# A change to a kernel

A Trainium2 kernel in raw Bass. Each change is traced through the code before it is run; then its result is given, and at the end why.

## The inputs

From the reference program:

~~~python
D_MODEL = 1024
BATCH = 1
SEQ = 1024
DEPTH = 1
MEM_LEN = 256
CONV_CH = D_MODEL // 4
CONV_K = 3
DIFF_HEADS = 4
DIFF_QK_DIM = D_MODEL // 16
DIFF_V_DIM = 2 * DIFF_QK_DIM
MEM_HEADS = 4
MEM_HEAD_DIM = D_MODEL // 16
DIFF_QK_TOTAL = DIFF_HEADS * 2 * DIFF_QK_DIM
DIFF_V_TOTAL = DIFF_HEADS * DIFF_V_DIM
MEM_TOTAL = MEM_HEADS * MEM_HEAD_DIM
IN_WIDTH = 3 * CONV_CH + 2 * DIFF_QK_TOTAL + DIFF_V_TOTAL + MEM_TOTAL
MIX_WIDTH = CONV_CH + DIFF_V_TOTAL + MEM_TOTAL
IN_SPLITS = (CONV_CH, 2 * CONV_CH, 3 * CONV_CH,
             3 * CONV_CH + DIFF_QK_TOTAL,
             3 * CONV_CH + 2 * DIFF_QK_TOTAL,
             3 * CONV_CH + 2 * DIFF_QK_TOTAL + DIFF_V_TOTAL)
N_BUCKETS = 32
MAX_DISTANCE = 128
Q_BLOCK = 128
N_EXPERTS = 32
TOP_K = 4
D_EXPERT = D_MODEL
SWIGLU_ALPHA = 1.702
SWIGLU_LIMIT = 7.0
EXPERT_BLOCK = 128
EPS = 1e-5
NEG = -1e30
kernel_name = "hymba_conv_diffattn_mem_moe_block"
_drawn_inputs = setup_inputs
def setup_inputs(seed: int = 0) -> dict:
    key = jax.random.key(seed)
    ks = jax.random.split(key, 20)
    f32 = jnp.float32
    L, D = DEPTH, D_MODEL
    nrm = lambda k, shape, s: jax.random.normal(k, shape, f32) * s
    gain = lambda k, shape: 1.0 + 0.01 * jax.random.normal(k, shape, f32)
    return {
        "x": jax.random.normal(ks[0], (BATCH, SEQ, D), f32),
        "mem": jax.random.normal(ks[1], (BATCH, MEM_LEN, D), f32),
        "rel_bias": nrm(ks[2], (N_BUCKETS, DIFF_HEADS), 0.5),
        "attn_norm_g": gain(ks[3], (L, D)),
        "w_mix_in": nrm(ks[4], (L, D, IN_WIDTH), D ** -0.5),
        "conv_w": nrm(ks[5], (L, CONV_K, CONV_CH), CONV_K ** -0.5),
        "lambda_qk": nrm(ks[6], (L, 4, DIFF_QK_DIM), 0.1),
        "diff_subln_g": gain(ks[7], (L, DIFF_V_DIM)),
        "mem_norm_g": gain(ks[8], (L, D)),
        "w_mem_kv": nrm(ks[9], (L, D, 2 * MEM_TOTAL), D ** -0.5),
        "w_mix_out": nrm(ks[10], (L, MIX_WIDTH, D), MIX_WIDTH ** -0.5),
        "ffn_norm_g": gain(ks[11], (L, D)),
        "router_w": nrm(ks[12], (L, D, N_EXPERTS), D ** -0.5),
        "router_b": nrm(ks[13], (L, N_EXPERTS), 0.01),
        "w_gate_up": nrm(ks[14], (L, N_EXPERTS, D, 2 * D_EXPERT), D ** -0.5),
        "b_gate_up": nrm(ks[15], (L, N_EXPERTS, 2 * D_EXPERT), 0.01),
        "w_down": nrm(ks[16], (L, N_EXPERTS, D_EXPERT, D), D_EXPERT ** -0.5),
        "b_down": nrm(ks[17], (L, N_EXPERTS, D), 0.01),
        "final_norm_g": gain(ks[18], (D,)),
    }
def setup_inputs(seed=0):
    import zlib
    import numpy as np
    out = dict(_drawn_inputs(seed))
    spreads = {}
    factors = {'diff_subln_g': 19.639,
     'mem_norm_g': 23.475,
     'b_gate_up': 34.859,
     'b_down': 118.953,
     'final_norm_g': 193.134,
     'ffn_norm_g': 5.739,
     'router_b': 19.197}
    for name, (base, spread) in spreads.items():
        noise = np.random.default_rng([zlib.crc32(name.encode()), seed]).standard_normal(out[name].shape)
        drawn = base * np.exp(spread * noise) if base else spread * noise
        out[name] = __import__('jax').numpy.asarray(drawn.astype(out[name].dtype))
    for name, factor in factors.items():
        out[name] = (out[name] * factor).astype(out[name].dtype)
    return out
~~~

## The kernel

This version passes the check below. Parts that the changes do not touch are left out, as marked.

~~~python
import math
from contextlib import ExitStack
import numpy as np
import concourse.bass as bass
from concourse import mybir
f32 = mybir.dt.float32
f32r = mybir.dt.float32r
bf16 = mybir.dt.bfloat16
i32 = mybir.dt.int32
u32 = mybir.dt.uint32
ALU = mybir.AluOpType
ACT = mybir.ActivationFunctionType
AX = mybir.AxisListType
P = 128
D = 1024
S = 1024
KD = D // P
NT = S // P
HALF = 512
MEM = 256
HEADS = 4
QK = 64
VD = 128
UW = 256
EXPERTS = 32
# ... lines 26 to 44 left out
SHORT = P // 2
# ... lines 46 to 57 left out
def hymba_kernel(nc, a, out):
    ctx = ExitStack()
    with ctx:
        def sb(name, shape, dt=f32):
# ... lines 62 to 83 left out
        work = sb("work", [P, 6144])
# ... lines 85 to 119 left out
        wk = work[:, :].rearrange("p (s n) -> p s n", n=1024)
# ... lines 121 to 126 left out
        def bias_part(region, at, part, n=1):
# ... lines 128 to 132 left out
        def w_low_part(u):
            at = home(u)
# ... lines 135 to 140 left out
        ident = sb("ident", [P, P])
# ... lines 142 to 150 left out
        sub_g = sb("sub_g", [P, VD])
# ... lines 152 to 155 left out
        picked = ctx.enter_context(nc.sbuf_tensor("picked", [P, 2, P + SHORT], f32r))
        line = wk[0:HEADS, 5, :]
# ... lines 158 to 161 left out
        eps = sb("eps", [P, 1])
# ... lines 163 to 168 left out
        m_sum = sb("m_sum", [P, 2, HEADS])
        m_inv = sb("m_inv", [P, 2, HEADS])
# ... lines 171 to 174 left out
        sq_junk = r_mem[:, 0:VD]
        o_ssq = sb("o_ssq", [P, NT * HEADS])
        o_std = sb("o_std", [P, NT * HEADS])
        o_rs = sb("o_rs", [P, NT * HEADS])
# ... lines 179 to 181 left out
        h2T = wk[:, 5, :].rearrange("p (k t) -> p k t", k=KD)
# ... lines 183 to 199 left out
        blank = wk[:, 5, 0:512].rearrange("p (n two) -> p n two", two=2)
        zeros = wk[:, 5, 512:768]
        iota_p = sb("iota_p", [P, 1])
        iota_pi = sb("iota_pi", [P, 1], i32)
        t32 = wk[0:64, 4, 0:256].rearrange("p (a e) -> p a e", e=EXPERTS)
# ... lines 205 to 210 left out
        nothing = sb("nothing", [1, 1 + BLOCKS, 16])
        ps = ctx.enter_context(nc.psum_tensor("ps", [P, 8, 512], f32))
        names = (
            "ident_made", "consts_made", "vecs_in", "vecT_ps", "vecT_made", "small_in", "mem_bias_in", "line_out",
# ... lines 215 to 221 stand in the diff
            "gain_in", "idx_in", "idx_moved", "idx_kept", "all_added", "pick_made",
            "bias_in", "bias_high", "bias_low", "picked",
            "w_high_made", "w_low_made", "limits_made", "below_made", "rest_made", "sum_made", "w_used", "up_read", "sig_made", "silu_made", "a_made",
            "a_turned", "a_high", "a_low", "y_made", "pe_item", "act_item", "dve_item",
# ... lines 226 to 278 left out
            if kind in ("v", "km", "vm", "mem"):
                return bank.rearrange("p (a n) -> p a n", a=2)
            return bank[0:HEADS, :] if kind == "line" else bank
        NG = len(groups)
# ... lines 283 to 299 stand in the diff
                    body("full")
                with eng.Else():
                    body("short")
            with eng.Else():
                without()
        def rows_of(kind):
            return slice(0, P if kind == "full" else SHORT)
# ... lines 307 to 316 left out
        def _(sp):
# ... lines 318 to 327 left out
            for n, name in enumerate(("attn_norm_g", "mem_norm_g")):
# ... lines 329 to 371 left out
            def load_biases():
                for at, name in enumerate(("b_gate_up", "b_down")):
                    sp.dma_start(bias_part(r_mem, at, 0), a[name][0]).then_inc(s["bias_in"], 16)
                    sp.dma_start(bias_part(r_mem, at, 1), a[name][0]).then_inc(s["bias_in"], 16)
                    sp.dma_start(bias_part(bias_again, at, 1), a[name][0]).then_inc(s["bias_in"], 16)
            def load_first(u):
                sp.dma_start(unit_slot(u), unit_source(0, u)).then_inc(s_w[home(u)], 16)
            sp.wait_ge(s["ds_diff"], NT * HEADS)
            sp.wait_ge(s["ds_av"], NT * HEADS)
            sp.dma_start(ffn_g, a["ffn_norm_g"][0].partition_broadcast(P)).then_inc(s["gain_in"], 16)
            early = [u for u in range(SLOTS) if home(u) in (4, 5, 6, 7, 8, 9)]
            for i in range(NT + 1):
# ... lines 384 to 386 left out
                if i < NT:
# ... lines 388 to 391 left out
                    sp.dma_start(wk[:, i % 2, :], x_v[P * i:P * i + P, :]).then_inc(s_x[i % 2], 16)
                if i >= 1:
                    j = i - 1
                    sp.wait_ge(s["e_x2"], 2 * i)
                    sp.dma_start(acc_d[P * j:P * j + P, :], wk[:, j % 2, :]).then_inc(s["x2_out"], 16)
                    sp.wait_ge(s["e_xn"], i)
                    sp.dma_start(h_d[P * j:P * j + P, :], wk[:, 2 + j % 2, :]).then_inc(s[f"xn_out{j % 2}"], 16)
# ... lines 399 to 408 left out
            with sp.Fori(0, MAX_ITEMS // GROUP) as group:
                size_group = sp.value_load(table[2:3, bass.ds(group * GROUP + 2, 1)], min_val=0, max_val=CAP + 1)
                with sp.If(size_group > 0):
                    with sp.Fori(0, GROUP) as place_in:
                        k = group * GROUP + place_in
                        here = sp.value_load(table[2:3, bass.ds(k + 2, 1)], min_val=0, max_val=CAP + 1)
                        with sp.If(here > 0):
# ... lines 416 to 420 left out
            for t in range(NT):
                sp.dma_start(final_tile(t), acc_d[P * t:P * t + P, :]).then_inc(s_final[t], 16)
                if t == 0:
                    sp.dma_start(wk[:, 5, :], a["final_norm_g"].partition_broadcast(P)).then_inc(s_gf, 16)
# ... lines 425 to 429 left out
        def _(pool):
            pool.memset(ident[:, :], 0.0).then_inc(s["pool_chain"], 1)
            pool.wait_ge(s["pool_chain"], 1)
            pool.affine_select(out=ident[:, :], in_=ident[:, :], compare_op=ALU.not_equal, fill=1.0, base=0,
                               pattern=[[-1, P]], channel_multiplier=1).then_inc(s["ident_made"], 1)
            pool.memset(eps[:, :], EPS).then_inc(s["ident_made"], 1)
# ... lines 436 to 444 left out
            z4 = zeros.unsqueeze(1).broadcast_to((P, 4, 256))
# ... lines 446 to 459 left out
            pool.tensor_copy(iota_p[:, :], iota_pi[:, :]).then_inc(s["pool_chain"], 1)
            pool.wait_ge(s["pool_chain"], 14)
            pool.nop().then_inc(s["consts_made"], 1)
            for n, value in enumerate((LIMIT, ALPHA * LIMIT)):
# ... lines 464 to 470 stand in the diff
                    pool.wait_ge(s["lists_blank"], 64)
                for c in range(TOPK):
                    pool.indirect_dma_start(
# ... lines 474 to 482 left out
            def gather(b, kind="full"):
# ... lines 484 to 487 left out
            def scatter(b, kind="full"):
# ... lines 489 to 492 left out
            load_list(slice(0, CAP))
# ... lines 494 to 513 left out
            with pool.Fori(0, MAX_ITEMS // GROUP) as group:
                size_group = pool.value_load(table[2:3, bass.ds(group * GROUP + 1, 1)], min_val=0, max_val=CAP + 1)
                with pool.If(size_group > 0):
                    with pool.Fori(0, GROUP) as place_in:
# ... lines 518 to 521 left out
                        with pool.If(size_now > 0):
                            with pool.If(size_far > 0):
# ... lines 524 to 529 left out
                                by_second(pool, size_far, lambda kind: gather(1, kind),
                                          lambda: pool.dma_start(nothing[0:1, 0, :], ident[0:1, 0:16]).then_inc(s_gather[1], 16))
# ... lines 532 to 537 left out
                            by_second(pool, size_now, lambda kind: scatter(1, kind),
                                      lambda: pool.dma_start(nothing[0:1, 1, :], ident[0:1, 0:16]).then_inc(s_scatter[1], 16))
                            pool.wait_ge(s_scatter[1], it * 16 + 32)
                            pool.sem_inc(s["pool_waited"], 1)
                            with pool.If(size_next > 0):
# ... lines 543 to 562 left out
        def _(pe):
# ... lines 564 to 567 left out
            pe.transpose(ps[:, 0, 0:22], vecs[:, :], ident[0:22, 0:22]).then_inc(s["vecT_ps"], 1)
            def turn_tile(t, ks):
                for k in ks:
                    ins = pe.transpose(ps[:, h_bank(t // 4, k), P * (t % 4):P * (t % 4) + P], x_tile(t)[:, P * k:P * k + P], ident[:, :])
# ... lines 572 to 577 left out
            for g in range(NG):
# ... lines 579 to 606 left out
                if kind == "t":
                    cols, toks = slice(P * x, P * x + P), slice(HALF * half, HALF * half + HALF)
# ... lines 609 to 612 left out
                elif kind == "v":
                    for n in range(2):
                        toks = slice(P * (x + n), P * (x + n) + P)
# ... lines 616 to 619 left out
                elif kind == "mem":
                    pe.wait_ge(s["x_normed"], 10)
                    for n in range(2):
                        for m in range(2):
                            last = pe.transpose(pair[:, n, P * m:P * m + P], x_tile(NT + m)[:, P * (x + n):P * (x + n) + P], ident[:, :])
# ... lines 625 to 632 left out
                else:
                    for n in range(2):
                        for k in range(KD):
                            last = mm(pair[:, n, :], memT[:, k, P * n:P * n + P], w[:, k, :], k == 0, k == KD - 1)
# ... lines 637 to 643 stand in the diff
                    for h in range(HEADS):
                        q = 64 * (h % 2)
# ... lines 646 to 653 stand in the diff
                        pe.wait_ge(s["ms_t_dve"], j)
# ... lines 655 to 662 stand in the diff
                        pe.wait_ge(s["ms_out"], j - 1)
                    for h in range(HEADS):
                        at = 2 * (h % 2) + h // 2
                        for m in range(2):
                            last = mm(ps[64 * (h % 2):64 * (h % 2) + 64, 6 + j % 2, P * (h // 2):P * (h // 2) + P],
                                      vm[:, m, QK * h:QK * h + QK],
                                      wk[:, 2 + j % 2, P * (2 * at + m):P * (2 * at + m) + P], m == 0, m == 1)
# ... lines 670 to 707 stand in the diff
                pe.wait_ge(s["e_y"], i + 1)
                if i >= 1:
                    pe.wait_ge(s["e_split"], i)
                for h in range(HEADS):
                    last = pe.transpose(ps[:, 4, P * h:P * h + P], o_all[:, i, P * h:P * h + P], ident[:, :])
# ... lines 713 to 725 left out
            for i in range(NT + 1):
# ... lines 727 to 733 left out
                if i >= 1:
# ... lines 735 to 738 left out
                    for k in range(KD):
                        last = pe.transpose(ps[:, 5 + k // 4, P * (k % 4):P * (k % 4) + P], wk[:, 2 + j % 2, P * k:P * k + P], ident[:, :])
# ... lines 741 to 767 left out
            pe.transpose(ps[0:3, 4, 0:64], table_f[:, :], ident[0:64, 0:64]).then_inc(s["tab_ps"], 1)
            pe.wait_ge(s["tab_made"], 1)
            def turn_x(b, bank=6):
                for half in range(2):
                    for k in range(4):
                        last = pe.transpose(ps[:, bank + half, P * k:P * k + P],
                                            xg[:, b, HALF * half + P * k:HALF * half + P * k + P], ident[:, :])
                last.then_inc(s_xturned[b], 1)
            def turn_a(c, kinds):
                for b in range(len(kinds)):
                    for k in range(4):
                        last = pe.transpose(ps[:, turn_bank(c, b), P * k:P * k + P], up_b[:, b, P * k:P * k + P], ident[:, :])
                last.then_inc(s["a_turned"], 1)
            def use_unit(it, u, kinds):
# ... lines 782 to 792 left out
                for b, kind in enumerate(kinds):
                    bank = ps[:, out_bank(side, c, b, kinds), :]
                    if half == 0:
# ... lines 796 to 806 left out
                        at = (D if side == "u" else 0) + HALF * c
# ... lines 808 to 816 left out
            def item(it, size_next, kinds):
# ... lines 818 to 825 left out
                with pe.If(size_next > 0):
# ... lines 827 to 833 left out
                with pe.If(size_next > P + 1):
# ... lines 835 to 837 left out
                with pe.Else():
# ... lines 839 to 847 left out
            with pe.Fori(0, MAX_ITEMS // GROUP) as group:
                size_group = pe.value_load(table[2:3, bass.ds(group * GROUP + 1, 1)], min_val=0, max_val=CAP + 1)
                with pe.If(size_group > 0):
                    with pe.Fori(0, GROUP) as place_in:
# ... lines 852 to 854 left out
                        with pe.If(size_now > 0):
# ... lines 856 to 858 left out
        def _(act):
            def high_part(u):
# ... lines 861 to 863 left out
                act.activation(w_hi(u), slot(u % PHASE1_SLOTS).rearrange("p k c -> p (k c)"), ACT.Copy)\
                    .then_inc(s["w_high"], 1)
            act.wait_ge(s["ident_made"], 2)
            for t in range(10):
# ... lines 868 to 870 left out
                act.activation(std[:, t:t + 1], ssq[:, t:t + 1], ACT.Sqrt, scale=1.0 / D, bias=eps[:, :]).then_inc(s["x_std"], 1)
                if t in (3, 7):
# ... lines 873 to 876 left out
                    for k in range(KD):
                        act.wait_ge(s["x_turned"], 4 if half == 0 else 5 + k // 4)
                        act.activation(hT_hi[:, k, HALF * half:HALF * half + HALF], ps[:, h_bank(half, k), :], ACT.Identity,
                                       scale=attn_g[:, k:k + 1]).then_inc(s["h_act"], 1)
            for g in range(0, NG, 2):
# ... lines 882 to 888 left out
                if groups[g][1] == "mem":
                    k = groups[g][2]
                    act.activation(memT[:, k, :], group_source(g)[:, 0, :], ACT.Identity, scale=mem_g[:, k:k + 1])
                    act.activation(memT[:, k + 1, :], group_source(g)[:, 1, :], ACT.Identity, scale=mem_g[:, k + 1:k + 2])\
                        .then_inc(s["proj_act"], 1)
                    continue
                act.activation(group_dest(g), group_source(g), ACT.Copy,
# ... lines 896 to 902 stand in the diff
                    if i >= 2:
                        act.wait_ge(s["ms_turned"], i - 1)
                    for h in range(HEADS):
                        act.activation(wk[:, i % 2, MEM * h:MEM * h + MEM],
# ... lines 907 to 932 stand in the diff
                                   scale=d_inv[:, n % 3, 0:1]).then_inc(s["ds_out"], 1)
# ... lines 934 to 956 stand in the diff
                high, _ = mix_parts(i)
                act.activation(high[:, 0:2, :], conv_b[:, :, P * i:P * i + P], ACT.Copy)
                act.activation(high[:, 6:8, :], mixT[:, 6:8, P * i:P * i + P], ACT.Copy)
                act.wait_ge(s["e_oT"], i + 1)
                act.activation(high[:, 2:6, :], ps[:, 4, :].rearrange("p (h t) -> p h t", h=HEADS), ACT.Copy).then_inc(s["e_high"], 1)
            for i in range(2):
                mix_high(i)
            for j in range(NT):
                act.wait_ge(s["e_x2"], 2 * j + 2)
                act.activation(wk[:, 4, :], wk[:, j % 2, :], ACT.Square, accum_out=e_ssq[:, j:j + 1]).then_inc(s["act_chain"], 1)
                act.wait_ge(s["act_chain"], 10 + j + 1)
                act.activation(e_std[:, j:j + 1], e_ssq[:, j:j + 1], ACT.Sqrt, scale=1.0 / D, bias=eps[:, :]).then_inc(s["e_x2_sq"], 1)
# ... lines 969 to 973 left out
                act.activation(h2T[:, 0:4, :], ps[:, 5, :].rearrange("p (k t) -> p k t", t=P), ACT.Copy).then_inc(s["e_hT_act"], 1)
                act.wait_ge(s["e_chosen"], j + 1)
                act.activation(top_exp[:, :], top8[:, 0:TOPK], ACT.Exp, bias=top_neg[:, :], accum_out=top_sum[:, :]).then_inc(s["e_exp"], 1)
                if j + 1 < NT:
                    act.preload_act_table(ACT.Sqrt)
            act.preload_act_table(ACT.Sigmoid)
            act.wait_ge(s["limits_made"], 2)
            def high_unit(it, u):
                act.wait_ge(s_w[home(u)], arrived(u, it))
                act.wait_ge(s["w_used"], it * 12 + (u + 1))
                act.activation(w_high_part(u), ring[:, home(u), :], ACT.Copy).then_inc(s["w_high_made"], 1)
            def pick_expert(e):
                act.activation(picked[:, :, 0:P], pick[:, :, e].bitcast(f32).broadcast_to((P, 2, P)), ACT.Copy)\
                    .then_inc(s["picked"], 1)
            def x_high(b, it, kind, bank=6):
                act.wait_ge(s_xturned[b], it + 1)
                cols = rows_of(kind)
                for half in range(2):
                    ins = act.activation(x_split[:, 4 * half:4 * half + 4, b, 0, cols],
                                         ps[:, bank + half, :].rearrange("p (k t) -> p k t", t=P)[:, :, cols], ACT.Copy)
                ins.then_inc(s_xhigh[b], 1)
            def gate_rest(it, c, kinds):
                if "short" in kinds:
                    b = kinds.index("short")
                    act.wait_ge(s["w_used"], it * 12 + (HI_SLOTS + 4 * c + 2))
                    act.wait_ge(s["a_made"], it * 2 + (c + 1))
                    act.activation(gate_b[0:SHORT, b, :], ps[SHORT:P, out_bank("g", c, b, kinds), :], ACT.Copy).then_inc(s["rest_made"], 1)
            def up_rest(it, c, kinds):
                if "short" in kinds:
                    b = kinds.index("short")
                    act.wait_ge(s["w_used"], it * 12 + (HI_SLOTS + 4 * c + 4))
                    act.wait_ge(s["a_turned"], it * 2 + (c + 1))
                    act.activation(up_b[0:SHORT, b, :], ps[SHORT:P, out_bank("u", c, b, kinds), :], ACT.Copy).then_inc(s["rest_made"], 1)
            def sigmoids(it, c, kinds):
                act.wait_ge(s["w_used"], it * 12 + (HI_SLOTS + 4 * c + 2))
                act.wait_ge(s["a_made"], it * 2 + (c + 1))
                for b, kind in enumerate(kinds):
                    rows = rows_of(kind)
                    if kind == "short":
                        act.wait_ge(s["sum_made"], it * 6 + (2 * c + 1))
                    ins = act.activation(sig_b[rows, b, :], gate_b[rows, b, :] if kind == "short" else ps[:, out_bank("g", c, b, kinds), :],
                                         ACT.Relu, scale=-1.0, bias=limits[rows, 0:1])
                ins.then_inc(s["below_made"], 1)
                act.wait_ge(s["below_made"], it * 2 + (c + 1))
                for b, kind in enumerate(kinds):
                    rows = rows_of(kind)
                    ins = act.activation(sig_b[rows, b, :], sig_b[rows, b, :], ACT.Sigmoid, scale=-ALPHA, bias=limits[rows, 1:2])
                ins.then_inc(s["sig_made"], 1)
            def a_high(it, c, kinds):
                act.wait_ge(s["a_turned"], it * 2 + (c + 2))
                for b, kind in enumerate(kinds):
                    cols = rows_of(kind)
                    ins = act.activation(a_split[:, 4 * c:4 * c + 4, b, 0, cols],
                                         ps[:, turn_bank(c, b), :].rearrange("p (k t) -> p k t", t=P)[:, :, cols], ACT.Copy)
                ins.then_inc(s["a_high"], 1)
            def results(it, c, kinds):
# ... lines 1030 to 1040 left out
                ins.then_inc(s["rest_made"] if "short" in kinds else s["y_made"], 1)
# ... lines 1042 to 1075 left out
            for u in range(LEAD):
                act.wait_ge(s_w[home(u)], arrived(u, 0))
                act.activation(w_high_part(u), ring[:, home(u), :], ACT.Copy).then_inc(s["w_high_made"], 1)
            act.wait_ge(s["bias_in"], 16 * 6)
            for at in range(2):
                act.activation(bias_part(mem_r, at, 0, 2), bias_part(r_mem, at, 0, 2), ACT.Copy).then_inc(s["bias_high"], 1)
# ... lines 1082 to 1087 left out
            with act.Fori(0, MAX_ITEMS // GROUP) as group:
                size_group = act.value_load(table[2:3, bass.ds(group * GROUP + 1, 1)], min_val=0, max_val=CAP + 1)
                with act.If(size_group > 0):
                    with act.Fori(0, GROUP) as place_in:
# ... lines 1092 to 1094 left out
                        with act.If(size_now > 0):
                            by_size(act, size_now, lambda kinds: item(it, size_next, kinds))
                            act.sem_inc(s["act_item"], 1)
            for t in range(NT):
                act.wait_ge(s_final[t], 16)
                act.activation(wk[:, 4, :], final_tile(t), ACT.Square, accum_out=e_ssq[:, t:t + 1]).then_inc(s["act_chain"], 1)
                act.wait_ge(s["act_chain"], 18 + t + 1)
                act.activation(e_std[:, t:t + 1], e_ssq[:, t:t + 1], ACT.Sqrt, scale=1.0 / D, bias=eps[:, :]).then_inc(s_fsq, 1)
        @block.vector
        def _(dve):
            chain = [0]
            def link(ins):
                chain[0] += 1
                ins.then_inc(s["dve_chain"], 1)
                dve.wait_ge(s["dve_chain"], chain[0])
# ... lines 1110 to 1116 left out
            for t in range(10):
                dve.wait_ge(s["x_std"], t + 1)
                link(dve.reciprocal(rstd[:, t:t + 1], std[:, t:t + 1]))
                dve.tensor_scalar(x_tile(t), x_tile(t), rstd[:, t:t + 1], None, ALU.mult).then_inc(s["x_normed"], 1)
                if t in (3, 7):
                    half = t // 4
                    low_part(half)
                    cols = slice(HALF * half, HALF * half + HALF)
                    for k in range(KD):
                        dve.wait_ge(s["h_act"], KD * half + k + 1)
                        dve.scalar_tensor_tensor(out=hT_lo(k)[:, cols], in0=ps[:, h_bank(half, k), :], scalar=attn_g[:, k:k + 1],
                                                 in1=hT_hi[:, k, cols].bitcast(f32), op0=ALU.mult, op1=ALU.subtract).then_inc(s["h_dve"], 1)
            dve.wait_ge(s["small_in"], 80)
            lv = lam_in.rearrange("p (a d) -> p a d", a=4)
            link(dve.tensor_tensor(lv[:, 0, :], lv[:, 0, :], lv[:, 1, :], ALU.mult))
            link(dve.tensor_tensor(lv[:, 2, :], lv[:, 2, :], lv[:, 3, :], ALU.mult))
            link(dve.reduce_sum(lam[:, 0:1], lv[:, 0, :], axis=AX.X))
            link(dve.reduce_sum(lam[:, 1:2], lv[:, 2, :], axis=AX.X))
            link(dve.tensor_scalar(sub_g[:, :], sub_g[:, :], 1.0 - LAM_INIT, None, ALU.mult))
            assert chain[0] == DOT_LINKS + 1
            for g in range(1, NG, 2):
# ... lines 1138 to 1142 left out
                if groups[g][1] == "mem":
                    k = groups[g][2]
                    dve.tensor_tensor(group_dest(g), group_source(g), mem_g[:, k:k + 2].unsqueeze(2).broadcast_to((P, 2, MEM)), ALU.mult)\
                        .then_inc(s["proj_dve"], 1)
                elif groups[g][1] == "line":
                    dve.tensor_scalar(group_dest(g), group_source(g), 1.0 / SCALE, None, ALU.mult).then_inc(s["proj_dve"], 1)
                else:
                    dve.tensor_copy(group_dest(g), group_source(g)).then_inc(s["proj_dve"], 1)
                if g == conv_ready + 2:
                    dve.wait_ge(s["proj_act"], conv_ready // 2 + 1)
                    dve.wait_ge(s["proj_dve"], conv_ready // 2 + 1)
                    for c in range(2):
                        link(dve.tensor_tensor(conv_u[:, c, :], conv_u[:, c, :], conv_c[:, c, :], ALU.mult))
                        link(dve.tensor_scalar(conv_c[:, c, :], conv_u[:, c, :], taps[:, 4 + c:5 + c], None, ALU.mult))
                        for tap in range(2):
                            late = 2 - tap
                            link(dve.scalar_tensor_tensor(out=conv_c[:, c, late:S], in0=conv_u[:, c, 0:S - late],
                                                          scalar=taps[:, 2 * tap + c:2 * tap + c + 1],
                                                          in1=conv_c[:, c, late:S], op0=ALU.mult, op1=ALU.add))
# ... lines 1162 to 1168 stand in the diff
                                           axis=AX.X, op=ALU.max))
# ... lines 1170 to 1187 stand in the diff
            link(dve.tensor_tensor(lam[:, 4:5], lam[:, 3:4], lam[:, 2:3], ALU.subtract))
# ... lines 1189 to 1200 stand in the diff
                                         accum_out=d_neg[:, j % 2, c:c + 1]).then_inc(s["ds_read"], 1)
            def difference(n):
                kv = P * (n // HEADS + 1)
                dve.wait_ge(s["ds_exp"], 2 * n + 2)
                if n >= 3:
                    dve.wait_ge(s["ds_out"], n - 2)
                link(dve.reciprocal(d_inv[:, n % 3, :], d_sum[:, n % 2, :]))
                link(dve.scalar_tensor_tensor(out=d_lam[:, n % 2:n % 2 + 1], in0=d_sum[:, n % 2, 0:1], scalar=lam[:, 5:6],
                                              in1=d_inv[:, n % 3, 1:2], op0=ALU.mult, op1=ALU.mult))
                p0, p1 = wk[:, 2 * (n % 2), 0:kv], wk[:, 2 * (n % 2) + 1, 0:kv]
                dve.scalar_tensor_tensor(out=p0, in0=p1, scalar=d_lam[:, n % 2:n % 2 + 1], in1=p0, op0=ALU.mult, op1=ALU.add)\
                    .then_inc(s["ds_diff"], 1)
# ... lines 1213 to 1231 stand in the diff
            def ranks_read(j):
                dve.wait_ge(s["e_rank"], j + 1)
                dve.tensor_copy(place[:, :], rank_place).then_inc(s["e_rank_read"], 1)
                dve.wait_ge(s["e_rank_read"], j + 1)
# ... lines 1236 to 1248 left out
            dve.memset(picked[:, :, P:P + SHORT].bitcast(f32), 0.0)
            for which in range(2):
                at = 2 * EXPERTS * which
                ins = dve.tensor_tensor(pick[:, which, :], ident[:, at:at + EXPERTS], ident[:, at + EXPERTS:at + 2 * EXPERTS], ALU.add)
            ins.then_inc(s["pick_made"], 1)
            def add_mixed(i, half):
                dve.wait_ge(s["e_mix"], 2 * i + half + 1)
                x_half = wk[:, i % 2, HALF * half:HALF * half + HALF]
                dve.tensor_tensor(x_half, ps[:, 2 * (i % 2) + half, :], x_half, ALU.add).then_inc(s["e_x2"], 1)
            def choose(j):
# ... lines 1259 to 1262 left out
                link(dve.tensor_scalar(top_neg[:, :], top8[:, 0:1], -1.0, None, ALU.mult))
# ... lines 1264 to 1275 left out
                link(dve.reciprocal(top_inv[:, :], top_sum[:, :]))
                link(dve.tensor_scalar(pay[:, j, :, 1], top_exp[:, :], top_inv[:, :], None, ALU.mult))
            def destinations(j):
                ranks_read(j)
                link(dve.scalar_tensor_tensor(out=place[:, :], in0=iota_e[:, :], scalar=float(S), in1=place[:, :], op0=ALU.mult, op1=ALU.add))
                for c in range(TOPK):
                    ins = dve.scalar_tensor_tensor(out=dest_j[:, c, :], in0=iota_e[:, :], scalar=top_e[:, j, c:c + 1], in1=place[:, :],
                                                   op0=ALU.is_equal, op1=ALU.mult)
# ... lines 1284 to 1286 left out
            for i in range(NT + 1):
# ... lines 1288 to 1292 left out
                if i >= 1:
                    dve.wait_ge(s["e_x2_sq"], j + 1)
                    link(dve.reciprocal(e_rstd[:, j:j + 1], e_std[:, j:j + 1]))
# ... lines 1296 to 1301 left out
                    dve.scalar_tensor_tensor(out=wk[:, 2 + j % 2, :], in0=wk[:, j % 2, :], scalar=e_rstd[:, j:j + 1], in1=ffn_g,
                                             op0=ALU.mult, op1=ALU.mult).then_inc(s["e_xn"], 1)
# ... lines 1304 to 1372 left out
            def add_rest(it, n, place, bank):
                dve.wait_ge(s["rest_made"], it * 6 + n)
                dve.tensor_tensor(place, ps[0:SHORT, bank, :], place, ALU.add).then_inc(s["sum_made"], 1)
# ... lines 1376 to 1405 left out
            def results(it, c, kinds):
                if "short" in kinds:
# ... lines 1408 to 1411 left out
                    dve.tensor_scalar(place, place, idx_now[0:SHORT, b, 1:2], None, ALU.mult).then_inc(s["y_made"], 1)
# ... lines 1413 to 1446 left out
            for at in range(2):
                dve.wait_ge(s["bias_high"], at + 1)
# ... lines 1449 to 1464 left out
            for t in range(NT):
                dve.wait_ge(s_fsq, t + 1)
                link(dve.reciprocal(e_rstd[:, t:t + 1], e_std[:, t:t + 1]))
                dve.scalar_tensor_tensor(out=final_tile(t), in0=final_tile(t), scalar=e_rstd[:, t:t + 1], in1=wk[:, 5, :],
                                         op0=ALU.mult, op1=ALU.mult).then_inc(s_fdone, 1)
# ... lines 1470 to 1486 left out
~~~

## The check

Each version is built for the chip and then run in the instruction-level simulator with its race detector on. The run must end, and the outputs must be finite and agree with the reference within bounds. A version can fail by a data race, a semaphore race, a deadlock, NaN or inf, wrong values, a read of memory that it has not written, or a refusal by the build. The simulator fills memory that was never written with NaN and refuses most reads of bytes that still belong to an earlier tile.

## Change 1, to the kernel above

~~~diff
--- before.py
+++ after.py
@@ -215,7 +215,7 @@
             "shifted_in", "lists_blank", "x_std", "x_normed", "x_turned", "h_act", "h_dve",
             "w_high", "w_split", "wo_high", "wo_split", "proj_done", "proj_act", "proj_dve", "act_chain", "dve_chain", "pool_chain",
             "ms_done", "ms_max", "ms_exp", "ms_prob", "ms_turned", "ms_t_act", "ms_t_dve", "ms_av", "ms_out",
-            "ds_done", "ds_read", "ds_exp", "ds_diff", "ds_turned", "ds_t_act", "ds_av", "ds_out", "ds_sq",
+            "ds_done", "ds_read", "ds_exp", "ds_diff", "ds_turned", "ds_t_act", "ds_av", "ds_out", "ds_sq", "o_std_made",
             "e_y", "e_oT", "e_high", "e_split", "e_mix", "e_x2", "e_x2_sq", "e_xn", "e_hT", "e_hT_act", "e_hT_dve",
             "e_log", "e_log_read", "e_chosen", "e_exp", "e_rank", "e_rank_read", "e_dest", "x2_out", "xn_out0",
             "listed", "lam_exp", "pool_waited", "xn_out1", "tab_f", "tab_ps", "tab_made",
@@ -283,17 +283,18 @@
         first_of = {kind: min(g for g in range(NG) if groups[g][1] == kind) for kind in ("line", "rev")}
         last_of = [max(g for g in range(NG) if groups[g][0] == u) for u in range(12)]
         conv_ready = max(g for g in range(NG) if groups[g][0] in (0, 1, 2))
+        SIDES = (1, 0)
         rank_place = ps[:, 7, EXPERTS:2 * EXPERTS]
         def turn_bank(c, b):
             return 6 + b if c == 0 else 2 * b
         def by_size(eng, size, body):
-            with eng.If(size > P + 1):
-                with eng.If(size > P + SHORT + 1):
+            with eng.If(size < P + 2):
+                body(("full",))
+            with eng.Else():
+                with eng.If(size < P + SHORT + 2):
+                    body(("full", "short"))
+                with eng.Else():
                     body(("full", "full"))
-                with eng.Else():
-                    body(("full", "short"))
-            with eng.Else():
-                body(("full",))
         def by_second(eng, size, body, without):
             with eng.If(size > P + 1):
                 with eng.If(size > P + SHORT + 1):
@@ -464,7 +465,7 @@
                 pool.memset(limits[:, n:n + 1], value).then_inc(s["limits_made"], 1)
             for b in range(BLOCKS):
                 pool.dma_start(nothing[0:1, 1 + b, :], ident[0:1, 0:16]).then_inc(s_scatter[b], 16)
-            pool.wait_ge(s["ds_sq"], NT * HEADS + 1)
+            pool.wait_ge(s["o_std_made"], 2)
             for i in range(NT):
                 pool.wait_ge(s["e_dest"], i + 1)
                 if i == 0:
@@ -637,7 +638,7 @@
                 last.then_inc(s["proj_done"], 1)
             pe.wait_ge(s["proj_act"], NG // 2)
             pe.wait_ge(s["proj_dve"], NG // 2)
-            for i in range(NT + 2):
+            for i in range(NT + 3):
                 if i < NT:
                     if i >= 2:
                         pe.wait_ge(s["ms_exp"], 4 * (i - 1))
@@ -646,8 +647,8 @@
                         last = mm(ps[:, 2 * (i % 2) + h % 2, MEM * (h // 2):MEM * (h // 2) + MEM],
                                   qmT[q:q + QK, h // 2, P * i:P * i + P], kmT[q:q + QK, h // 2, :], True, True)
                     last.then_inc(s["ms_done"], 1)
-                if 1 <= i <= NT:
-                    j = i - 1
+                if 2 <= i < NT + 2:
+                    j = i - 2
                     pe.wait_ge(s["ms_prob"], j + 1)
                     if j >= 1:
                         pe.wait_ge(s["ms_t_act"], j)
@@ -655,8 +656,8 @@
                     for n in range(8):
                         last = pe.transpose(ps[:, 4 + n // 4, P * (n % 4):P * (n % 4) + P], wk[:, j % 2, P * n:P * n + P], ident[:, :])
                     last.then_inc(s["ms_turned"], 1)
-                if i >= 2:
-                    j = i - 2
+                if i >= 3:
+                    j = i - 3
                     pe.wait_ge(s["ms_t_act"], j + 1)
                     pe.wait_ge(s["ms_t_dve"], j + 1)
                     if j >= 2:
@@ -670,38 +671,40 @@
                     last.then_inc(s["ms_av"], 1)
             NU = NT * HEADS
             pe.wait_ge(s["ms_exp"], 4 * NT)
-            pe.wait_ge(s["ms_t_act"], NT)
-            pe.wait_ge(s["ms_t_dve"], NT)
-            pe.wait_ge(s["ms_out"], NT)
-            for j in range(NU + 2):
+            for j in range(NU + 3):
                 if j < NU:
                     i, h = divmod(j, HEADS)
                     kv = P * (i + 1)
-                    for c in range(2):
+                    for at, c in enumerate(SIDES):
                         if j >= 1:
-                            pe.wait_ge(s["ds_read"], 2 * j - 1 + c)
+                            pe.wait_ge(s["ds_read"], 2 * j - 1 + at)
                         for n in range(0, kv, 512):
                             last = mm(ps[:, 2 * c + n // 512, 0:min(512, kv - n)], qT[QK * c:QK * c + QK, h, P * i:P * i + P],
                                       kT[QK * c:QK * c + QK, h, n:min(n + 512, kv)], True, True)
                         last.then_inc(s["ds_done"], 1)
-                if j >= 2:
+                if 2 <= j < NU + 2:
                     n = j - 2
+                    pe.wait_ge(s["ds_diff"], n + 1)
+                    if n >= 1:
+                        pe.wait_ge(s["ds_t_act"], n)
+                    else:
+                        pe.wait_ge(s["ms_t_act"], NT)
+                        pe.wait_ge(s["ms_t_dve"], NT)
+                    for b in range(n // HEADS + 1):
+                        last = pe.transpose(ps[:, 4 + b // 4, P * (b % 4):P * (b % 4) + P], wk[:, 2 * (n % 2), P * b:P * b + P], ident[:, :])
+                    last.then_inc(s["ds_turned"], 1)
+                if j >= 3:
+                    n = j - 3
                     i, h = divmod(n, HEADS)
                     pe.wait_ge(s["ds_t_act"], n + 1)
                     if n >= 2:
                         pe.wait_ge(s["ds_out"], n - 1)
+                    else:
+                        pe.wait_ge(s["ms_out"], NT)
                     for b in range(i + 1):
                         last = mm(ps[:, 6 + n % 2, 0:VD], wk[:, 4 + n % 2, P * b:P * b + P], v_rows[:, b, VD * h:VD * h + VD], b == 0, b == i)
                     last.then_inc(s["ds_av"], 1)
-                if 1 <= j <= NU:
-                    n = j - 1
-                    pe.wait_ge(s["ds_diff"], n + 1)
-                    if n >= 1:
-                        pe.wait_ge(s["ds_t_act"], n)
-                    for b in range(n // HEADS + 1):
-                        last = pe.transpose(ps[:, 4 + b // 4, P * (b % 4):P * (b % 4) + P], wk[:, 2 * (n % 2), P * b:P * b + P], ident[:, :])
-                    last.then_inc(s["ds_turned"], 1)
-            pe.wait_ge(s["ds_out"], NU)
+            pe.wait_ge(s["ds_t_act"], NU)
             pe.wait_ge(s["wo_split"], 16)
             pe.wait_ge(s["consts_made"], 1)
             def turn_heads(i):
@@ -896,7 +899,13 @@
                                scale=1.0 / SCALE if groups[g][1] == "line" else 1.0).then_inc(s["proj_act"], 1)
             act.wait_ge(s["dve_chain"], DOT_LINKS)
             act.activation(lam[:, 2:4], lam[:, 0:2], ACT.Exp).then_inc(s["lam_exp"], 1)
-            for i in range(NT + 1):
+            for i in range(NT + 2):
+                if i >= 2:
+                    j = i - 2
+                    act.wait_ge(s["ms_turned"], j + 1)
+                    if j >= 2:
+                        act.wait_ge(s["ms_av"], j - 1)
+                    act.activation(wk[:, 2 + j % 2, 0:512], ps[:, 4, :], ACT.Copy).then_inc(s["ms_t_act"], 1)
                 if i < NT:
                     act.wait_ge(s["ms_done"], i + 1)
                     act.wait_ge(s["ms_max"], i + 1)
@@ -907,26 +916,29 @@
                                        ps[:, 2 * (i % 2) + h // 2, MEM * (h % 2):MEM * (h % 2) + MEM], ACT.Exp,
                                        scale=SCALE, bias=m_neg[:, i % 2, h:h + 1], accum_out=m_sum[:, i % 2, h:h + 1])\
                             .then_inc(s["ms_exp"], 1)
-                if i >= 1:
-                    j = i - 1
-                    act.wait_ge(s["ms_turned"], j + 1)
-                    if j >= 2:
-                        act.wait_ge(s["ms_av"], j - 1)
-                    act.activation(wk[:, 2 + j % 2, 0:512], ps[:, 4, :], ACT.Copy).then_inc(s["ms_t_act"], 1)
             NU = NT * HEADS
             act.wait_ge(s["ms_turned"], NT)
             act.wait_ge(s["ms_av"], NT)
-            def exponentials(j, c):
-                kv = P * (j // HEADS + 1)
-                act.wait_ge(s["ds_read"], 2 * j + c + 1)
+            def exponentials(j, at):
+                kv, c = P * (j // HEADS + 1), SIDES[at]
+                act.wait_ge(s["ds_read"], 2 * j + at + 1)
                 src = wk[:, 2 * (j % 2) + c, 0:kv]
                 act.activation(src, src, ACT.Exp, scale=-1.0, bias=d_neg[:, j % 2, c:c + 1], accum_out=d_sum[:, j % 2, c:c + 1])\
                     .then_inc(s["ds_exp"], 1)
-            for j in range(NU + 2):
+            for j in range(NU + 3):
+                if 2 <= j < NU + 2:
+                    n = j - 2
+                    nb = n // HEADS + 1
+                    act.wait_ge(s["ds_turned"], n + 1)
+                    if n >= 2:
+                        act.wait_ge(s["ds_av"], n - 1)
+                    act.activation(wk[:, 4 + n % 2, 0:P * nb], ps[:, 4:6, :].rearrange("p b n -> p (b n)")[:, 0:P * nb], ACT.Copy)\
+                        .then_inc(s["ds_t_act"], 1)
                 if j < NU:
                     exponentials(j, 0)
-                if j >= 2:
-                    n = j - 2
+                    exponentials(j, 1)
+                if j >= 3:
+                    n = j - 3
                     i, h = divmod(n, HEADS)
                     act.wait_ge(s["ds_av"], n + 1)
                     act.activation(o_all[:, i, VD * h:VD * h + VD], ps[:, 6 + n % 2, 0:VD], ACT.Copy,
@@ -934,23 +946,15 @@
                     act.wait_ge(s["ds_out"], n + 1)
                     act.activation(sq_junk[:, :], o_all[:, i, VD * h:VD * h + VD], ACT.Square,
                                    accum_out=o_ssq[:, n:n + 1]).then_inc(s["ds_sq"], 1)
-                if 1 <= j <= NU:
-                    n = j - 1
-                    nb = n // HEADS + 1
-                    act.wait_ge(s["ds_turned"], n + 1)
-                    if n >= 2:
-                        act.wait_ge(s["ds_av"], n - 1)
-                    act.activation(wk[:, 4 + n % 2, 0:P * nb], ps[:, 4:6, :].rearrange("p b n -> p (b n)")[:, 0:P * nb], ACT.Copy)\
-                        .then_inc(s["ds_t_act"], 1)
-                if j < NU:
-                    exponentials(j, 1)
                 if NU - 16 <= j < NU:
                     q, part = divmod(j - (NU - 16), 4)
                     cols = slice(HALF * part, HALF * part + HALF)
                     act.wait_ge(s_w[q], 16 * 4)
                     act.activation(w_out_hi(q)[:, cols], ring[:, q, cols], ACT.Copy).then_inc(s["wo_high"], 1)
-            act.wait_ge(s["ds_sq"], NU)
-            act.activation(o_std[:, :], o_ssq[:, :], ACT.Sqrt, scale=1.0 / VD, bias=eps[:, :]).then_inc(s["ds_sq"], 1)
+                if j in (NU, NU + 2):
+                    heads = slice(0, NU - HEADS) if j == NU else slice(NU - HEADS, NU)
+                    act.wait_ge(s["ds_sq"], j - 2)
+                    act.activation(o_std[:, heads], o_ssq[:, heads], ACT.Sqrt, scale=1.0 / VD, bias=eps[:, :]).then_inc(s["o_std_made"], 1)
             def mix_high(i):
                 if i >= 2:
                     act.wait_ge(s["e_mix"], 2 * (i - 1))
@@ -1162,7 +1166,7 @@
                         link(dve.tensor_tensor(conv_b[:, c, :], conv_b[:, c, :], conv_c[:, c, :], ALU.mult))
                     assert chain[0] == CONV_LINKS
             dve.wait_ge(s["proj_act"], NG // 2)
-            for i in range(NT + 2):
+            for i in range(NT + 3):
                 if i < NT:
                     dve.wait_ge(s["ms_done"], i + 1)
                     link(dve.tensor_reduce(m_max[:, i % 2, :], ps[:, 2 * (i % 2):2 * (i % 2) + 2, :].rearrange("p b (a n) -> p (b a) n", a=2),
@@ -1170,18 +1174,20 @@
                     if i >= 2:
                         dve.wait_ge(s["ms_exp"], 4 * (i - 1))
                     dve.tensor_scalar(m_neg[:, i % 2, :], m_max[:, i % 2, :], -SCALE, None, ALU.mult).then_inc(s["ms_max"], 1)
-                    dve.wait_ge(s["ms_exp"], 4 * (i + 1))
-                    link(dve.reciprocal(m_inv[:, i % 2, :], m_sum[:, i % 2, :]))
-                    pv = wk[:, i % 2, :].rearrange("p (h n) -> p h n", h=HEADS)
-                    dve.tensor_tensor(pv, pv, m_inv[:, i % 2, :].unsqueeze(2).broadcast_to((P, HEADS, MEM)), ALU.mult).then_inc(s["ms_prob"], 1)
                 if 1 <= i <= NT:
                     j = i - 1
+                    dve.wait_ge(s["ms_exp"], 4 * (j + 1))
+                    link(dve.reciprocal(m_inv[:, j % 2, :], m_sum[:, j % 2, :]))
+                    pv = wk[:, j % 2, :].rearrange("p (h n) -> p h n", h=HEADS)
+                    dve.tensor_tensor(pv, pv, m_inv[:, j % 2, :].unsqueeze(2).broadcast_to((P, HEADS, MEM)), ALU.mult).then_inc(s["ms_prob"], 1)
+                if 2 <= i < NT + 2:
+                    j = i - 2
                     dve.wait_ge(s["ms_turned"], j + 1)
                     if j >= 2:
                         dve.wait_ge(s["ms_av"], j - 1)
                     dve.tensor_copy(wk[:, 2 + j % 2, 512:1024], ps[:, 5, :]).then_inc(s["ms_t_dve"], 1)
-                if i >= 2:
-                    j = i - 2
+                if i >= 3:
+                    j = i - 3
                     dve.wait_ge(s["ms_av"], j + 1)
                     dve.tensor_copy(mixT[:, 6:8, P * j:P * j + P], ps[:, 6 + j % 2, 0:256].rearrange("p (c t) -> p c t", c=2)).then_inc(s["ms_out"], 1)
             dve.wait_ge(s["lam_exp"], 1)
@@ -1189,12 +1195,12 @@
             link(dve.tensor_scalar(lam[:, 5:6], lam[:, 4:5], -LAM_INIT, None, ALU.add))
             NU = NT * HEADS
             dve.wait_ge(s["ms_av"], NT)
-            def scores_read(j, c):
+            def scores_read(j, at):
                 i, h = divmod(j, HEADS)
-                kv = P * (i + 1)
-                dve.wait_ge(s["ds_done"], 2 * j + c + 1)
+                kv, c = P * (i + 1), SIDES[at]
+                dve.wait_ge(s["ds_done"], 2 * j + at + 1)
                 if j >= 2:
-                    dve.wait_ge(s["ds_turned"], j - 1)
+                    dve.wait_ge(s["ds_turned"] if c == 0 else s["ds_diff"], j - 1)
                 sc = wk[:, 2 * (j % 2) + c, 0:kv]
                 raw = ps[:, 2 * c:2 * c + 2, :].rearrange("p b n -> p (b n)")[:, 0:kv]
                 dve.tensor_tensor_reduce(sc, raw, master[:, h, S - kv:S], scale=-SCALE, scalar=3e38, op0=ALU.add, op1=ALU.min,
@@ -1213,19 +1219,22 @@
             for j in range(NU + 1):
                 if j < NU:
                     scores_read(j, 0)
+                    scores_read(j, 1)
                 if j >= 1:
                     difference(j - 1)
-                if j < NU:
-                    scores_read(j, 1)
                 if NU - 15 <= j <= NU:
                     q, part = divmod(j - (NU - 15), 4)
                     cols = slice(HALF * part, HALF * part + HALF)
                     dve.wait_ge(s["wo_high"], j - (NU - 15) + 1)
                     dve.tensor_tensor(w_lo_r[:, q, cols], ring[:, q, cols], w_out_hi(q)[:, cols].bitcast(f32), ALU.subtract)\
                         .then_inc(s["wo_split"], 1)
-            dve.wait_ge(s["ds_sq"], NU + 1)
-            link(dve.reciprocal(o_rs[:, :], o_std[:, :]))
+            def invert_std(n, heads):
+                dve.wait_ge(s["o_std_made"], n)
+                link(dve.reciprocal(o_rs[:, heads], o_std[:, heads]))
+            invert_std(1, slice(0, NU - HEADS))
             def norm_heads(i):
+                if i == NT - 1:
+                    invert_std(2, slice(NU - HEADS, NU))
                 ov = o_all[:, i, :].rearrange("p (h n) -> p h n", h=HEADS)
                 link(dve.tensor_tensor(ov, ov, o_rs[:, HEADS * i:HEADS * i + HEADS].unsqueeze(2).broadcast_to((P, HEADS, VD)), ALU.mult))
                 dve.tensor_tensor(ov, ov, sub_g[:, :].unsqueeze(1).broadcast_to((P, HEADS, VD)), ALU.mult).then_inc(s["e_y"], 1)
~~~

### Trace

1. The diff by hunks.
 - The name `o_std_made` is added, one more semaphore.
 - `SIDES = (1, 0)` is added, and `by_size` is rebuilt with `<` tests.
 - Pool waits `o_std_made` 2 in place of `ds_sq` 33.
 - PE memory loop: `NT + 3` trips, transposes at lag 2, value products at lag 3 (banks 0-7, `wk` 0-3).
 - PE difference loop: `NU + 3` trips, side 1 first, lags 2 and 3. The opening waits move inside, and the tail waits `ds_t_act`.
 - ACT memory loop: the copy of bank 4 moves ahead of the exponentials.
 - ACT difference loop: the copy first, both exponentials together, output at lag 3, and `o_std` in two pieces.
 - DVE memory loop: normalisation at lag 1, copies at lags 2 and 3.
 - DVE difference loop: both reads precede `difference`, with a wait per side, and `o_rs` comes in two pieces.

2. `by_size`: sizes up to 129 give one full block, 130 to 193 full plus short, and 194 upward two full. The old `> 129` and `> 193` tests give the same split. Each `Else` directly follows its `If`. The visible body counters derive from `it`, so the order in which the bodies are emitted changes no printed count.

3. Can the memory pipeline block?
 - Trip 0: PE `ms_done` 1, DVE `ms_max` 1, ACT `ms_exp` 4. Trip 1: DVE posts `ms_max` 2, then needs `ms_exp` 4 and posts `ms_prob` 1.
 - Trip 2: PE scores need `ms_exp` 4; the transposes of 0 need `ms_prob` 1. ACT first waits `ms_turned` 1 and copies bank 4. DVE posts `ms_max` 3, needs `ms_exp` 8 from ACT trip 1, then `ms_turned` 1.
 - Trip 5: PE needs `ms_exp` 16, `ms_prob` 4, `ms_t_act` 3 and `ms_t_dve` 3, all from trips up to 5 and none behind a later PE item. ACT needs `ms_turned` 4 and `ms_av` 2; PE trip 4 gave the latter.
 - Last: ACT and DVE copy j=7 at i=9; PE multiplies j=7 at i=10, and DVE drains it at i=10. No cycle.

4. Reuse in that loop.
 - Exponential i overwrites `wk[i % 2]` and `m_sum[i % 2]` after `ms_turned` i-1. That follows `ms_prob` i-1, so the reciprocal and product of i-2 are over.
 - `m_neg` waits `ms_exp` 4(i-1), the readers of i-2.
 - `wk[2 + j % 2]` waits `ms_av` j-1.
 - Banks 4 and 5 wait for both copies; bank 6 + j%2 waits `ms_out` j-1.
 - Score banks wait on the exponentials, which follow the maximum through `ms_max`. These close.

5. Entry to the difference part, where three opening waits move inside the PE loop.
 - Side 1 writes banks 2-3 and side 0 banks 0-1. `ms_exp` 32 covers all their readers.
 - Transpose n=0 writes bank 4 after `ms_t_act` 8 and `ms_t_dve` 8.
 - Value products n=0 and n=1 take the `else` and wait `ms_out` 8 before banks 6 and 7.
 - DVE waits `ms_av` 8 before writing `wk`; that lies past `ms_turned` 8, so slots 0-3 are free.

6. Counts under `SIDES`. For j=5 the first write, banks 2-3, waits `ds_read` 9, which is five reads of side 1 and four of side 0. The second waits 10. DVE waits `ds_done` 11 then 12; ACT waits `ds_read` 11 then 12. `difference` waits `ds_exp` 2n+2 and so needs both sides whichever goes first. The indices follow.

7. Is a `wk` slot overwritten early at j=5? Side 1 writes `wk[3]`, last read by `difference(3)` on DVE; `ds_diff` 4 is waited. Side 0 writes `wk[2]`, read by the transposes of 3; `ds_turned` 4 is waited. `d_neg` of 3 was consumed before `ds_exp` 8, which `difference(3)` had waited. `d_sum` of 3 was read by two linked DVE instructions before `scores_read(5)`, which gates the new exponential. `d_inv[n % 3]` waits `ds_out` n-2, so the output of n-3 is over.

8. Deadlock in the difference loop, trip j=5.
 - PE scores need `ds_read` 9 and 10, from DVE trip 4. Transposes of 3 need `ds_diff` 4, DVE trip 4, and `ds_t_act` 3, first in ACT trip 4.
 - `difference(3)` needs `ds_exp` 8, ACT trip 3, and `ds_out` 1, the end of ACT trip 3. That needs `ds_av` 1 from PE trip 3.
 - ACT trip 5 opens with `ds_turned` 4 and `ds_av` 2, from PE trips 5 and 4, copies, then takes reads 11 and 12. DVE's side 0 read waits `ds_turned` 4, which PE issues after scores 5 only.
 - Value product 2 needs `ds_t_act` 3 and `ds_out` 1. Every edge points back in time.
 - Drain: ACT copies n=31 at j=33 and outputs n=31 at j=34. PE finishes at j=34 and DVE at j=32.

9. Weight split: ACT makes piece j-16 at j=16..31; DVE at j=17..32 waits `wo_high` j-16. ACT's trip j-1 has supplied that, and it does not depend on DVE trip j.

10. `o_std` in two pieces. At ACT j=32 the output block handled n=29, so `ds_sq` reaches 30, exactly j-2, and columns 0:28 are complete. At j=34 it reaches 32, and columns 28:32 are written. DVE inverts 0:28 after 1, and 28:32 after 2 inside `norm_heads(7)`. Heads 24-27 of tile 6 are inside the first piece. Both increments come from ACT, which the Trainium skill's PSUM page describes as strict FIFO, and each Sqrt has its own columns.

11. Does early normalisation meet late ACT work? DVE rewrites `o_all[:, 0..6]` while ACT writes only `o_all[:, 7]`: disjoint. PE's `turn_heads(0)` writes bank 4 after `ds_t_act` 32, the last ACT read of banks 4-5. ACT may still read banks 6 and 7; the skill's rule is bank by quadrant, so bank 4 does not meet them. Later mix work needs `e_high`, issued by ACT after its whole loop, so banks 0-3 and 6 are safe.

12. DVE also reaches `picked` and `pick` sooner, since it passes `o_std_made` 1 rather than `ds_sq` 33. `picked` has its own allocation. The placement of `pick` is left out, as are the exact calls of `norm_heads`. Pool's replacement wait, 2, follows `ds_sq` 32 and is as strong as the old one.

13. Other `dve_chain` users: the checked constants precede the moved links. The printed difference is one extra reciprocal link, counted by `link` itself. A left-out wait on `ds_sq` 33 would hang, but none is printed.

14. No fault follows from the printed lines. The riskiest new access is the side 0 write of `wk[2 * (j % 2)]` now issued ahead of `difference`. It is closed by `dve.wait_ge(s["ds_turned"] if c == 0 else s["ds_diff"], j - 1)`. The forecast is a pass, with residual risk in left-out aliases around the earlier DVE start.

Verdict before the run: it passes the check (chance of passing: 85 in 100).

### Result

The version passed the check. It also gave the right result on a Trainium2 chip.

## Why change 1 passed

A near version failed with a data race:

~~~text
RaceCondition: Single-core race (core 0)
WRITE(work) without proper synchronization with prior op READ(work) which is DVE instruction #151, but this WRITE is only synchronized with DVE instructions through #150.
Prior Instruction I-6970 : DVE TensorScalarPtr wait:S[dve_chain]>=45 out=[dt.float32@work_set:[[6144, 128], [1, 128]]] in=[dt.float32@work_set+1024:[[6144, 128], [1, 128]], dt.float32@d_lam_set:[[2, 128], [1, 1]], dt.float32@work_set:[[6144, 128], [1, 128]]] op0=AluOpType.mult reverse0=False op1=AluOpType.add reverse1=False apply_transpose=False is_tensor_scalar_addr=False is_scalar_tensor_tensor=True is_tensor_tensor_scan=False negate_second_output=False  update:S[ds_diff]++1
[cut]
~~~

From that version to this one:

~~~diff
--- before.py
+++ after.py
@@ -1200,6 +1200,6 @@
                 kv, c = P * (i + 1), SIDES[at]
                 dve.wait_ge(s["ds_done"], 2 * j + at + 1)
-                if j >= 2 and c == 0:
-                    dve.wait_ge(s["ds_turned"], j - 1)
+                if j >= 2:
+                    dve.wait_ge(s["ds_turned"] if c == 0 else s["ds_diff"], j - 1)
                 sc = wk[:, 2 * (j % 2) + c, 0:kv]
                 raw = ps[:, 2 * c:2 * c + 2, :].rearrange("p b n -> p (b n)")[:, 0:kv]
~~~

The place that could most easily break is the side 1 scratch slot `wk[2 * (j % 2) + 1, 0:kv]`. `SIDES` now makes side 1 the first DVE read of each trip. In trip j it overwrites the slot that `difference(j - 2)`, issued at the end of trip j-1, still reads as `p1`.

No other wait covers this. The `ds_done` wait leads back only to `ds_read` 2j-1, which DVE issues before `difference(j - 2)`. The line that covers it is `dve.wait_ge(s["ds_turned"] if c == 0 else s["ds_diff"], j - 1)`. `ds_diff` at j-1 means that `difference(j - 2)` has completed. Side 0 waits `ds_turned` instead, because PE's transposes read `p0` afterwards.

The near version waited only `if j >= 2 and c == 0`. Its message names the prior read: the DVE instruction with output at `work_set`, an input at `work_set+1024` and update `ds_diff`. That is `difference(n)` for an even n. The writer is not named; it is likely `scores_read(n + 2, 0)` on side 1. It was synchronized only through #150, one short of #151.

In the kernel before the change, the read of either side waited `ds_turned` at j-1, which follows `ds_diff` at j-1, so both sides were covered.

The deciding rule comes from the message: the checker wants a wait even between two DVE instructions.

The trace in hindsight. The forecast was right. Step 7 decided it: at j=5, `wk[3]` is guarded by `ds_diff` 4 and `wk[2]` by `ds_turned` 4.

Step 14 is false in "the side 0 write of `wk[2 * (j % 2)]` now issued ahead of `difference`". Side 0 already stood ahead of `difference(j - 1)` before the change. The write that moved ahead is side 1, `wk[2 * (j % 2) + 1]`, and it is the one left unguarded in the near version. The line that step quotes does close it.

Steps 12, 13 and 14 left doubts about `pick`, a left-out `ds_sq` wait and unseen aliases. The passing run settles these for this version, and the chip result was also right.

To carry over. When two reads on one engine swap order, or the wait that one of them carried is narrowed, check each scratch slot that they overwrite separately for a wait or an explicit drain that covers its last reader, even when that reader is on the same engine.
